# A change to a kernel

A Trainium2 kernel in Tile. Each change is traced through the code before it is run; then its result is given, and at the end why.

## The inputs

From the reference program:

~~~python
D_MODEL = 2048
BATCH = 1
SEQ = 512
DEPTH = 1
M_HEADS = 4
M_DQK = 128
M_DV = 256
M_CHUNK = 128
GATE_CAP = 15.0
A_HEADS = 8
A_DH = 64
A_DV = 2 * A_DH
Q_BLOCK = 128
ROPE_THETA = 10000.0
D_FF = -(-8 * D_MODEL // (3 * 256)) * 256
N_BRANCH = 2
EPS = 1e-6
M_WIDTH = M_HEADS * M_DV
A_WIDTH = A_HEADS * A_DV
SPLIT_SIZES = (M_HEADS * M_DQK, M_HEADS * M_DQK, M_WIDTH, M_WIDTH, 4 * M_HEADS,
               A_HEADS * 2 * A_DH, A_HEADS * 2 * A_DH, A_WIDTH, N_BRANCH * D_MODEL)
D_IN = sum(SPLIT_SIZES)
IN_OFFSETS = tuple(int(o) for o in np.cumsum(SPLIT_SIZES)[:-1])
kernel_name = 'hybrid_mlstm_diffattn_encoder'
_first_inputs = setup_inputs
_narrow_inputs = setup_inputs
~~~

The reference program's inputs, by name, type and shape:

~~~text
x: float32 [1, 512, 2048]
norm1_w: float32 [1, 2048]
w_in: float32 [1, 2048, 10256]
b_igate: float32 [1, 2, 4]
b_fgate: float32 [1, 2, 4]
b_branch_gate: float32 [1, 4096]
mlstm_norm_w: float32 [1, 1024]
lam_q1: float32 [1, 64]
lam_k1: float32 [1, 64]
lam_q2: float32 [1, 64]
lam_k2: float32 [1, 64]
attn_norm_w: float32 [1, 128]
w_branch_m: float32 [1, 1024, 2048]
w_branch_a: float32 [1, 1024, 2048]
w_out: float32 [1, 2048, 2048]
norm2_w: float32 [1, 2048]
w_ffn_in: float32 [1, 2048, 11264]
w_ffn_out: float32 [1, 5632, 2048]
final_norm_w: float32 [2048]
~~~

## The kernel

This version passes the check below. Parts that the changes do not touch are left out, as marked.

~~~python
import math
from contextlib import ExitStack
import numpy as np
import concourse.bacc as bacc
import concourse.bass as bass
import concourse.tile as tile
from concourse import mybir
from concourse.bass_utils import run_bass_kernel_spmd
from concourse.masks import make_identity
F32 = mybir.dt.float32
F32R = mybir.dt.float32r
AF = mybir.ActivationFunctionType
ALU = mybir.AluOpType
AX = mybir.AxisListType
PSUM = bass.MemoryType.PSUM
DRAM = bass.MemoryType.DRAM
P = 128
S = 512
NT = S // P
D = 2048
KD = D // P
DFF = 5632
NFF = DFF // P
NFB = DFF // 512
AH = 8
ADH = 64
ADV = 128
MH = 4
MDK = 128
MDV = 256
MW = MH * MDV
AW = AH * ADV
EPS = 1e-6
CAP = 15.0
LAM_INIT = 0.8 - 0.6 * math.exp(-0.3 * 0)
O_MQ, O_MK, O_MV, O_MO, O_MG = 0, 512, 1024, 2048, 3072
O_AQ, O_AK, O_AV, O_GT = 3088, 4112, 5136, 6160
def _pack(w, cols, kt):
    w = w[:, cols]
    n = w.shape[0] // (kt * P)
    return np.ascontiguousarray(
        w.reshape(n, kt, P, w.shape[1]).transpose(0, 2, 1, 3).reshape(n, P, kt * w.shape[1]))
def _pack7(w, blocks):
    w = w.reshape(w.shape[0] // 512, 2, 2, P, w.shape[1])
    b = np.stack([np.stack([w[..., c:c + 512] for c in lots]) for lots in blocks])
    b = b.transpose(0, 2, 4, 1, 5, 3, 6)
    return np.ascontiguousarray(b.reshape(*b.shape[:5], 1024))
def _cols(*spans):
    return np.concatenate([np.arange(a, a + n) for a, n in spans])
def pack_inputs(inp):
# ... lines 51 to 55 left out
    a["xT"] = np.ascontiguousarray(x.T.reshape(KD, P, S))
    def stack(w, spans, kt):
        return np.concatenate([_pack(w, _cols(*s), kt) for s in spans])
    a["w_aqk"] = stack(w_in, [[(O_AQ + h * 128, 128), (O_AK + h * 128, 128)] for h in range(AH)], 4)
    a["w_mv0"] = stack(w_in, [[(O_MV, 256), (O_MG, 16)]], 2)
# ... lines 61 to 69 left out
    def col(v, n):
        return np.ascontiguousarray(v.reshape(n, P).T)
# ... lines 72 to 87 left out
def build(ctx, tc, a, out):
    nc = tc.nc
    V, A, G, T = nc.vector, nc.scalar, nc.gpsimd, nc.tensor
    const = ctx.enter_context(tc.tile_pool(name="const", bufs=1))
    small = ctx.enter_context(tc.tile_pool(name="small", bufs=4))
    wpool = ctx.enter_context(tc.tile_pool(name="wpool", bufs=3))
    xpool = ctx.enter_context(tc.tile_pool(name="xpool", bufs=16))
    tpool = ctx.enter_context(tc.tile_pool(name="tpool", bufs=39))
    ppool = ctx.enter_context(tc.tile_pool(name="ppool", bufs=4))
    pspool = ctx.enter_context(tc.tile_pool(name="pspool", bufs=8, space=PSUM))
    dpool = ctx.enter_context(tc.tile_pool(name="dpool", bufs=1, space=DRAM))
    def ps(name):
        return pspool.tile([P, 512], F32, tag="ps", name=name)
    def t_(name, dt=F32, shape=(P, 512)):
        return tpool.tile(list(shape), dt, tag="t", name=name)
    def x_(name, dt=F32):
        return xpool.tile([P, 1024], dt, tag="x", name=name)
    def sm(name, n, tag=None, bufs=None):
        return small.tile([P, n], F32, tag=tag or name, name=name, bufs=bufs)
    PAIRS = ((0, 0), (0, 1), (1, 0))
    def mm3(dst, lhs, rhs, first, last, skip=False):
        for i, (l, r) in enumerate(PAIRS):
            T.matmul(dst, lhs[l], rhs[r], start=first and i == 0, stop=last and i == 2,
                     skip_group_check=skip)
    def split(src, hi, lo):
        A.copy(hi, src)
        V.tensor_tensor(lo, src, hi.bitcast(F32), ALU.subtract)
    chunks, pieces, sources, raws, ready = [], [], [], [], []
    AHEAD = 2
    def source(name, src, x=False):
        sources.append((name, src, x))
        return len(sources) - 1
    def piece(name, need, make):
        pieces.append((name, need, make))
    def plain(r, kt):
        def make(name):
            raw = raws[r]
            raws[r] = None
            return parts(name, raw, kt)
        return make
    def parts(name, src, kt):
        n = src.shape[-1]
        hi = wpool.tile([P, n], F32R, tag="hi", name=f"whi_{name}")
        lo = wpool.tile([P, n], F32R, tag="lo", name=f"wlo_{name}")
        split(src, hi, lo)
        return tuple(w.rearrange("p (k c) -> p k c", k=kt) for w in (hi, lo))
    def chunk(name, srcs, kt, cols, body):
        first = len(pieces)
        for i, s_ in enumerate(srcs):
            cuts = range(1) if first or i else range(kt)
            n = kt // len(cuts)
            for k in cuts:
                r = source(f"{name}_{i}{k}", s_[:, k * n * cols:(k + 1) * n * cols])
                piece(f"{name}_{i}{k}", r, plain(r, n))
        chunks.append((name, body(name, iter(range(first, len(pieces))))))
    def load(n):
        while len(raws) <= min(n, len(sources) - 1):
            name, src, x = sources[len(raws)]
            raw = (x_(f"raw_{name}") if x else
                   wpool.tile([P, src.shape[-1]], F32, tag="raw", name=f"raw_{name}", bufs=6))
            nc.sync.dma_start(raw, src)
            raws.append(raw)
    def issue(n):
        while len(ready) <= min(n, len(pieces) - 1):
            name, need, make = pieces[len(ready)]
            load(need + (8 if sources[need][2] is not None else 6))
            ready.append(make(name))
    def take(it):
        n = next(it)
        issue(n + AHEAD)
        w = ready[n]
        ready[n] = None
        return w
    done, tasks, clock = set(), [], [0]
    def later(ns, fn):
        tasks.append((clock[0] + ns, fn))
        tasks.sort(key=lambda t: t[0])
    def tick(ns):
        clock[0] += ns
        while tasks and tasks[0][0] <= clock[0]:
            tasks.pop(0)[1]()
    owed = [0]
    def one():
        name, body = chunks[0]
        step = next(body, None)
        if step is None:
            chunks.pop(0)
            done.add(name)
            return 0
        tick(step)
        return step
    def advance(ns):
        owed[0] += ns
        while owed[0] > 0 and chunks:
            owed[0] -= one()
    def until(ready_):
        while not ready_():
            if chunks:
                one()
            else:
                tasks.pop(0)[1]()
    def upto(name):
        while name not in done:
            one()
    MM = 216
    def proj_a(name, it, act, nk, post, mid=None):
        blk = [ps(f"{name}_b{b}") for b in range(2)]
        kk = g = 0
        while kk < nk:
            w = take(it)
            for k in range(w[0].shape[1]):
# ... lines 199 to 205 left out
            g += 1
        post(blk)
    def proj_b(name, it, mg, lhs, post, step=None):
        if mg:
            banks = [ps(f"{name}_p{t}") for t in range(NT)]
# ... lines 211 to 214 left out
        kk = -1
        while kk < KD - 1:
            w = take(it)
            for k in range(w[0].shape[1]):
                kk += 1
                for t in range(NT):
                    mm3(view[t], lhs(kk, t), [w[0][:, k], w[1][:, k]],
                        kk == 0 and (mg or t % 2 == 0), kk == KD - 1, skip=not mg)
                yield 6 * MM
                if step:
                    step(kk)
        post(view)
    def proj_c(name, it, lhs, start, post):
        start()
        banks = [ps(f"{name}_p{t}") for t in range(NT)]
        kk = 0
        while kk < 8:
            w = take(it)
            for k in range(w[0].shape[1]):
                hi, lo = lhs[kk]
                for t in range(NT):
                    sl = slice(t * P, (t + 1) * P)
                    mm3(banks[t], [hi[:, sl], lo[:, sl]], [w[0][:, k], w[1][:, k]],
                        kk == 0, kk == 7)
                    if t % 2:
                        yield 6 * MM
                work()
                kk += 1
        post(banks)
    BANK = {"Q1": "a", "Q2": "a", "Q6": "b", "Q7": "b", "Q4": "b", "Q5": "c", "Q3": "c"}
    LEFT = {"Q1": "X11", "Q6": "S2", "Q5": "S1", "Q2": "X12", "Q7": "S3", "Q3": "S4", "Q4": "X22"}
    behind = []
    def work(must=False):
        if behind:
            ready_, fn = behind[0]
            while must and not ready_():
                tasks.pop(0)[1]()
            if ready_():
                behind.pop(0)
                fn()
    def seven(name, src, order, forms, post, start=None, plain=None, spare=False,
              during=None):
        first = len(pieces)
        t2, seq = {}, []
        def raw(g, half, lot, n):
            return source(f"{name}_{n}{g}", src(g, half, lot),
                          len(sources) % 2 == 1 if spare else None)
        def t1_make(r11, r12):
            def make(nm):
                V.tensor_tensor(raws[r12], raws[r12], raws[r11], ALU.add)
                return parts(nm, raws[r12], 2)
            return make
        def t2_make(r12, r22, g):
            def make(nm):
                t2[g] = (x_(f"{nm}_t2") if spare else
                         ppool.tile([P, 1024], F32, tag="p", name=f"{nm}_t2"))
                V.tensor_tensor(t2[g], raws[r12], raws[r22], ALU.add)
                return parts(nm, t2[g], 2)
            return make
        def t3_make(r12, r22):
            def make(nm):
                V.tensor_tensor(raws[r12], raws[r12], raws[r22], ALU.add)
                return parts(nm, raws[r12], 2)
            return make
        def t4_make(r21, g):
            def make(nm):
                w = parts(nm, raws[r21], 2)
                V.tensor_tensor(t2[g], t2[g], raws[r21], ALU.add)
                return w
            return make
        def held(get):
            return lambda nm: parts(nm, get(), 2)
        def add(q_, g, need, make, to=None, posts=None):
            piece(f"{name}_{q_}{g}", need, make)
            to = to or [(BANK[q_], LEFT[q_])]
            if posts is None:
                posts = [q_] if g == order[-1] else []
            seq.append((q_, g, to, posts))
        for g in order:
            r = [raw(g, 0, 0, "a"), raw(g, 0, 1, "b"), raw(g, 1, 1, "c")]
            add("Q1", g, r[0], held(lambda r=r: raws[r[0]]))
            add("Q5", g, r[1], t1_make(r[0], r[1]))
            add("Q6", g, r[2], t2_make(r[1], r[2], g))
        for g in order:
            if g != order[-1]:
                r = [raw(g, 1, 0, "d"), raw(g, 1, 1, "f"), raw(g, 0, 1, "e")]
                add("Q2", g, r[0], t4_make(r[0], g))
                add("Q3", g, r[1], held(lambda r=r: raws[r[1]]))
                add("Q7", g, r[2], t3_make(r[2], r[1]))
            else:
                none = None if plain is None else []
                r = [raw(g, 1, 1, "f"), raw(g, 0, 1, "e"), raw(g, 1, 0, "d")]
                add("Q7", g, r[1], t3_make(r[1], r[0]))
                add("Q3", g, r[0], held(lambda r=r: raws[r[0]]), posts=none)
                add("Q2", g, r[2], t4_make(r[2], g), posts=none)
        if plain is not None:
            for n, at, to, posts in (
                    ("W12", (0, 1), [("c", "X11"), ("d", "X21")], []),
                    ("W22", (1, 1), [("c", "X12"), ("d", "X22")], ["D", "Q3"]),
                    ("W11", (0, 0), [("a", "X11"), ("b", "X21")], []),
                    ("W21", (1, 0), [("a", "X12"), ("b", "X22")], ["Q2"])):
                r = raw(plain, *at, n)
                add(n, plain, r, held(lambda r=r: raws[r]), to, posts)
        for g in order:
            add("Q4", g, len(sources) - 1, held(lambda g=g: t2[g]))
        def body(nm, it):
            bank = {k: [ps(f"{nm}_{k}{i}") for i in range(2)] for k in "abc"}
            last = {b_: n for n, (_, _, to, _) in enumerate(seq) for b_, _ in to}
            begun = set()
            for n, (q_, g, to, posts) in enumerate(seq):
                if start and g == order[0]:
                    start(q_)
                w = take(it)
                for b_, f_ in to:
                    if b_ not in bank:
                        bank[b_] = [ps(f"{nm}_{b_}{i}") for i in range(2)]
                    while f_ not in forms(g):
                        work(True)
                    hi, lo = forms(g)[f_]
                    for k in range(2):
                        for i in range(2):
                            sl = slice(i * P, (i + 1) * P)
                            mm3(bank[b_][i], [hi[:, k, sl], lo[:, k, sl]],
                                [w[0][:, k], w[1][:, k]], b_ not in begun and k == 0,
                                n == last[b_] and k == 1, skip=True)
                        yield 6 * MM
                    begun.add(b_)
                    if b_ != to[-1][0]:
                        work()
                for q_ in posts:
                    post(q_, bank)
                if during:
                    during(n)
                work()
        chunks.append((name, body(name, iter(range(first, len(pieces))))))
    def half(name):
        return t_(name).rearrange("p (k c) -> p k c", k=2)
    def fresh(name):
        return {f"X{i}{j}": half(f"{name}_X{i}{j}") for i in (1, 2) for j in (1, 2)}
    def factor(name, n, out, f_, src):
        if n:
            w = x_(f"{name}_{f_}", F32R)
            w = [w[:, :512], w[:, 512:]]
        else:
            w = [t_(f"{name}_{f_}{i}", F32R) for i in "hl"]
        w = tuple(x.rearrange("p (k c) -> p k c", k=2) for x in w)
        split(src, *w)
        out[f_] = w
    def kept(name, g, out, X, place=lambda n: n < 16):
        def s1():
            X["S"] = half(f"{name}_S")
            V.tensor_tensor(X["S"], X["X21"], X["X22"], ALU.subtract)
            factor(name, place(7 * g + 1), out, "S1", X["S"])
        def s2():
            V.tensor_tensor(X["S"], X["S"], X["X11"], ALU.subtract)
            factor(name, place(7 * g + 2), out, "S2", X["S"])
        def s3():
            V.tensor_tensor(X["X21"], X["X11"], X["X21"], ALU.subtract)
            factor(name, place(7 * g + 4), out, "S3", X["X21"])
        def s4():
            V.tensor_tensor(X["S"], X["S"], X["X12"], ALU.add)
            factor(name, place(7 * g + 5), out, "S4", X["S"])
        return ([lambda: factor(name, place(7 * g + 0), out, "X11", X["X11"]), s1, s2],
                [lambda: factor(name, place(7 * g + 3), out, "X12", X["X12"]), s4, s3,
                 lambda: factor(name, place(7 * g + 6), out, "X22", X["X22"])])
    def loaded(name, g, out, src):
        def two(n, fs):
            X = {}
            def load_():
                for f_ in fs:
                    X[f_] = half(f"{name}_{f_}")
                    G.dma_start(X[f_], src[f_].rearrange("p (k c) -> p k c", k=2))
            return load_, [lambda f_=f_, k=7 * g + n + i: factor(name, k < 16, out, f_, X.pop(f_))
                           for i, f_ in enumerate(fs)]
        return two(0, ("X11", "S1", "S2")), two(3, ("X12", "S3", "S4", "X22"))
    def ahead(steps):
        for n, (ld, fns) in enumerate(steps):
            if n == 0 and ld:
                ld()
            nxt = steps[n + 1][0] if n + 1 < len(steps) else None
            def head(fn=fns[0], nxt=nxt):
                if nxt:
                    nxt()
                fn()
            behind.extend([(lambda: True, fn) for fn in [head] + fns[1:]])
    def when(ready_, fns):
        behind.extend([(ready_, fn) for fn in fns])
    ident = const.tile([P, P], F32, name="ident")
    make_identity(nc, ident)
    ones = const.tile([P, P], F32, name="ones")
    G.memset(ones, 1.0)
    ones_r = const.tile([P, P], F32R, name="ones_r")
    V.tensor_copy(ones_r, ones)
    zero = const.tile([P, P], F32, name="zero")
    G.memset(zero, 0.0)
    mhalf = const.tile([P, 16], F32, name="mhalf")
    G.memset(mhalf, -0.5)
    maskf = const.tile([P, P], F32, name="maskf")
    maskb = const.tile([P, P], F32, name="maskb")
# ... lines 414 to 417 left out
    def cload(name, n, bcast=False):
        t = const.tile([P, n], F32, name=f"c_{name}")
        G.dma_start(t, a[name].broadcast_to([P, n]) if bcast else a[name])
        return t
    def pow_rstd(dst, ss, n, width):
        m = sm("pw_in", 16)
        V.tensor_scalar(m[:, :width], ss, 1.0 / n, EPS, ALU.mult, ALU.add)
        G.tensor_tensor(dst, m[:, :width], mhalf[:, :width], ALU.pow)
    def bc_rows(cols, name):
        p = ps(name)
        for t in range(NT):
            dg = small.tile([P, P], F32, tag="diag", name=f"{name}_d{t}", bufs=2)
            V.tensor_scalar(dg, ident, cols[:, t:t + 1], None, ALU.mult)
            T.matmul(p[:, t * P:(t + 1) * P], ones, dg, start=True, stop=True)
        return p
    xs, q, vals, sig, mqk, mval, has, hms = [], {}, {}, {}, {}, {}, [], []
    mixf, h2f, fgf = {}, {}, {}
    rstd1 = const.tile([P, NT], F32, name="rstd1")
    env, pre = {}, {}
    xf = [{} for _ in range(4)]
    mixa = [[dpool.tile([P, 512], F32, name=f"mixa{t}_{c}") for c in range(4)] for t in range(NT)]
    had = [dpool.tile([P, 512], F32, name=f"ha{h}_d") for h in range(AH)]
    mv0d = [dpool.tile([P, 512], F32, name=f"mv0_d{i}") for i in range(2)]
    def rope(p, name, scale, key):
        t = t_(f"{name}_t")
        A.copy(t, p)
        sw = t_(f"{name}_sw")
        for c in range(2):
# ... lines 446 to 448 left out
        def rest():
# ... lines 450 to 457 left out
            for c in range(2):
# ... lines 459 to 461 left out
                if key[1]:
                    G.dma_start(lc[c][oth], lc[c][own])
            later(5000, lambda: q.__setitem__(key, (hc, lc)))
        later(14000 if key[0] == 0 else 9000, rest)
    def qk_chunk(h):
        def post(b):
            rope(b[0], f"q{h}", ADH ** -0.5, (h, 0))
            rope(b[1], f"k{h}", 1.0, (h, 1))
        chunk(f"aqk{h}", [a["w_aqk"][h * 4 + i] for i in range(4)], 4, 256,
              lambda n, it: proj_a(n, it, xs, KD, post))
    def scaled_split(src, scale, hi, lo):
        A.activation(hi, src, AF.Copy, scale=scale)
        V.scalar_tensor_tensor(lo, src, scale, hi.bitcast(F32), ALU.mult, ALU.subtract)
    def v_fetch(p):
        raw = [t_(f"av{p}_{i}") for i in range(2)]
        for t in range(NT):
            G.dma_start(raw[t // 2][:, t % 2 * 256:t % 2 * 256 + 256],
                        pre["av", t, p // 2][:, p % 2 * 256:p % 2 * 256 + 256])
        return raw
    def v_split(p, raw):
        h = [t_(f"av{p}_h{i}", F32R) for i in range(2)]
        l = [t_(f"av{p}_l{i}", F32R) for i in range(2)]
        for i in range(2):
            split(raw[i], h[i], l[i])
        vals[p] = (h, l)
    def pre_chunk(b, key, n, off=None):
        v1, u2, v5 = ([None, None] for _ in range(3))
        bias = []
        nm = f"{key}{n}"
        def start(q_):
            if q_ == "Q2" and off is not None:
                for l in range(2):
                    bias.append(t_(f"{nm}_b{l}"))
                    o = off + n * 1024 + l * 512
                    G.dma_start(bias[l], a["bbr"][:, o:o + 512].broadcast_to([P, 512]))
        def put(t, l, src, dst):
            r = rstd1[:, t:t + 1]
            if off is not None:
                V.scalar_tensor_tensor(dst, src, r, bias[l], ALU.mult, ALU.add)
                A.activation(dst, dst, AF.Sigmoid)
            else:
                A.activation(dst, src, AF.Copy if key == "av" else AF.Sigmoid, scale=r)
            d = dpool.tile([P, 512], F32, name=f"{nm}_d{t}{l}")
            nc.scalar.dma_start(d, dst)
            pre[key, t, 2 * n + l] = d
        def post(q_, bank):
            a_, b_, c_ = (bank[k] for k in "abc")
            for i in range(2):
                if q_ == "Q1":
                    v1[i] = t_(f"{nm}_v1{i}")
                    A.copy(v1[i], a_[i])
                elif q_ == "Q5":
                    v5[i] = t_(f"{nm}_v5{i}")
                    V.tensor_tensor(v5[i], c_[i], v1[i], ALU.subtract)
                elif q_ == "Q6":
                    u2[i] = t_(f"{nm}_u2{i}")
                    V.tensor_tensor(u2[i], b_[i], v1[i], ALU.add)
                elif q_ == "Q7":
                    V.tensor_tensor(v5[i], v5[i], b_[i], ALU.subtract)
                    put(2 + i, 1, v5[i], v5[i])
                elif q_ == "Q3":
                    V.tensor_tensor(u2[i], c_[i], u2[i], ALU.subtract)
                    put(i, 1, u2[i], u2[i])
                elif q_ == "Q2":
                    put(i, 0, a_[i], t_(f"{nm}_c{i}"))
                else:
                    V.tensor_tensor(v1[i], b_[i], v1[i], ALU.add)
                    put(2 + i, 0, v1[i], v1[i])
        seven(nm, lambda g, h_, l: a["w_pre"][b, g, h_, l], range(4), lambda g: xf[g], post,
              start, during=xagain if b == 5 else None)
    def ba_chunk(c):
        gt = []
        def start():
            for t in range(NT):
                gt.append(t_(f"ga{c}_{t}"))
                G.dma_start(gt[t], pre["ga", t, c])
        def post(banks):
            for t in range(NT):
                V.tensor_tensor(gt[t], banks[t], gt[t], ALU.mult)
                G.dma_start(mixa[t][c], gt[t])
        chunk(f"ba{c}", [a["w_ba"][c * 4 + i] for i in range(4)], 2, 512,
              lambda n, it: proj_c(n, it, has, start, post))
    def bm_chunk(c):
        gt, ma = [], []
        def start():
            for t in range(NT):
                gt.append(t_(f"gm{c}_{t}"))
                G.dma_start(gt[t], pre["gm", t, c])
            for t in range(NT):
                ma.append(t_(f"mixa{c}_{t}"))
                G.dma_start(ma[t], mixa[t][c])
        def post(banks):
            X = {}
            for t in range(NT):
                V.tensor_tensor(gt[t], banks[t], gt[t], ALU.mult)
                V.tensor_tensor(gt[t], gt[t], ma[t], ALU.add)
                if t % 2:
                    later(1500 + 1500 * t, lambda t=t: turned(f"mix{c}", gt[t - 1:t + 1], 0, X,
                                                              t // 2, None))
            mixf[c] = {}
            one, two = kept(f"mix{c}", c, mixf[c], X, lambda n: n < 8 or n >= 21)
            when(lambda: len(X) >= 4, one + two)
        chunk(f"bm{c}", [a["w_bm"][c * 4 + i] for i in range(4)], 2, 512,
              lambda n, it: proj_c(n, it, hms, start, post))
    def mqk_chunk(h):
        def post(b):
            r = []
            for i, sc in ((0, 1.0), (1, MDK ** -0.5)):
                t = t_(f"mqk{h}_t{i}")
                V.scalar_tensor_tensor(t, b[i], sc, env["rbc"], ALU.mult, ALU.mult)
                hh, ll = t_(f"mqk{h}_h{i}", F32R), t_(f"mqk{h}_l{i}", F32R)
                split(t, hh, ll)
                r.append((hh, ll))
            mqk[h] = r
        chunk(f"mqk{h}", [a["w_mqk"][h * 4 + i] for i in range(4)], 4, 256,
              lambda n, it: proj_a(n, it, xs, KD, post))
    def mv_first():
        def post(view):
            g = sm("g_raw", 64, bufs=1)
            env["g"] = g
            for i in range(2):
                raw = t_(f"mv0_{i}")
                for t in range(2):
                    A.copy(raw[:, t * 256:(t + 1) * 256], view[2 * i + t][:, :256])
                    V.tensor_copy(g[:, (2 * i + t) * 16:(2 * i + t + 1) * 16],
                                  view[2 * i + t][:, 256:272])
                G.dma_start(mv0d[i], raw)
        def lhs(kk, t):
            f_ = xf[kk // 4][f"X{t // 2 + 1}{kk % 2 + 1}"]
            sl = slice(t % 2 * P, t % 2 * P + P)
            return [p_[:, kk % 4 // 2, sl] for p_ in f_]
        chunk("mv0", [a["w_mv0"][i] for i in range(8)], 2, 272,
              lambda n, it: proj_b(n, it, True, lhs, post, lambda kk: work()))
    def mv_split(h, view):
        vh = ppool.tile([P, NT, 258], F32R, tag="p", name=f"mvh{h}")
        vl = ppool.tile([P, NT, 258], F32R, tag="p", name=f"mvl{h}")
        V.tensor_copy(vh[:, :, 256:258], ones[:, 0:8].rearrange("p (t c) -> p t c", c=2))
        V.tensor_copy(vl[:, :, 256:258], zero[:, 0:8].rearrange("p (t c) -> p t c", c=2))
        for t in range(NT):
            scaled_split(view[t][:, :256], rstd1[:, t:t + 1], vh[:, t, 0:256], vl[:, t, 0:256])
        mval[h] = (vh, vl)
    def mv_chunk(h):
        def lhs(kk, t):
            return [p_[:, t * P:(t + 1) * P] for p_ in xs[kk]]
        def post(view):
            mv_split(h, view)
            while h == MH - 1 and len(has) < AH:
                ha_split()
        def step(kk):
            if kk % 2 == 0:
                ha_fetch()
            elif kk > 4:
                ha_split()
        chunk(f"mv{h}", [a["w_mv"][(h - 1) * 4 + i] for i in range(4)], 4, 256,
              lambda n, it: proj_b(n, it, False, lhs, post, step if h == MH - 1 else None))
    haraw = []
    def ha_fetch():
        if len(haraw) < AH:
            haraw.append(t_(f"har{len(haraw)}"))
            G.dma_start(haraw[-1], had[len(haraw) - 1])
    def half_split(name, src, out):
        hl = x_(name, F32R)
        split(src, hl[:, :512], hl[:, 512:])
        out.append((hl[:, :512], hl[:, 512:]))
    def ha_split():
        if len(has) < AH:
            half_split(f"hahl{len(has)}", haraw[len(has)], has)
    x1d = [[dpool.tile([P, 512], F32, name=f"x1d{t}_{c}") for c in range(4)] for t in range(NT)]
    def added(nm, n, src, final, plain=False):
        x = {}
        def tile_(q, i):
            x[q, i] = t_(f"{nm}_x{q}{i}")
            return x[q, i]
        def place(q, i):
            return (i if q < 20 else 2 + i), 2 * n + (q - 1) % 10
        def fetch(q, i):
            G.dma_start(x[q, i], src(*place(q, i)), accum_op=ALU.add)
        def end(q, i):
            t, c = place(q, i)
            final(t, c, x[q, i])
        def post(q_, bank):
            a_, b_, c_ = (bank[k] for k in "abc")
            for i in range(2):
                if q_ == "Q1":
                    for q, sc in ((22, -1.0), (12, -1.0), (21, 1.0)):
                        A.activation(tile_(q, i), a_[i], AF.Copy, scale=sc)
                    fetch(21, i)
                elif q_ == "Q5":
                    V.tensor_tensor(x[22, i], x[22, i], c_[i], ALU.add)
                    G.dma_start(tile_(11, i), src(*place(11, i)))
                elif q_ == "Q6":
                    V.tensor_tensor(x[12, i], x[12, i], b_[i], ALU.subtract)
                elif q_ == "Q7":
                    V.tensor_tensor(x[22, i], x[22, i], b_[i], ALU.subtract)
                    if not plain:
                        fetch(22, i)
                        later(8000, lambda i=i: end(22, i))
                elif q_ == "D":
                    V.tensor_tensor(x[22, i], x[22, i], bank["d"][i], ALU.add)
                    fetch(22, i)
                    later(8000, lambda i=i: end(22, i))
                elif q_ == "Q3":
                    V.tensor_tensor(x[12, i], x[12, i], c_[i], ALU.add)
                    fetch(12, i)
                    later(8000, lambda i=i: end(12, i))
                elif q_ == "Q2":
                    V.tensor_tensor(x[11, i], x[11, i], a_[i], ALU.add)
                    end(11, i)
                else:
                    V.tensor_tensor(x[21, i], x[21, i], b_[i], ALU.add)
                    end(21, i)
        return post
    def turned(nm, src, cols, out, i, keep, scale=None):
        for j in (1, 2):
            f_ = f"X{i + 1}{j}"
            tp = ps(f"{nm}_T{i}{j}")
            for k in range(2):
                kk = 2 * k + j - 1
                for t in range(2):
                    T.transpose(tp[:, k * 256 + t * P:k * 256 + (t + 1) * P],
                                src[t][:, cols + kk * P:cols + (kk + 1) * P], ident)
            out[f_] = half(f"{nm}_{f_}")
            tv = tp.rearrange("p (k c) -> p k c", k=2)
            if scale is None:
                A.copy(out[f_], tv)
            else:
                for k in range(2):
                    kk = 2 * k + j - 1
                    A.activation(out[f_][:, k], tv[:, k], AF.Copy, scale=scale(kk))
            if keep and f_ in keep:
                nc.scalar.dma_start(keep[f_].rearrange("p (k c) -> p k c", k=2), out[f_])
        if keep and "S1" in keep and len(out) == 4:
            def sum_(f_, to, l, r, op):
                V.tensor_tensor(to, l, r, op)
                nc.sync.dma_start(keep[f_].rearrange("p (k c) -> p k c", k=2), to)
            S = half(f"{nm}_S1")
            sum_("S1", S, out["X21"], out["X22"], ALU.subtract)
            sum_("S3", out["X21"], out["X11"], out["X21"], ALU.subtract)
            sum_("S2", out["X11"], S, out["X11"], ALU.subtract)
            sum_("S4", out["X12"], out["X12"], out["X11"], ALU.add)
    def spilled(nm, fs=tuple(LEFT.values())):
        return {f_: dpool.tile([P, 512], F32, name=f"{nm}_{f_}d") for f_ in fs}
# ... lines 704 to 707 left out
    def wo_chunk(n):
        def final(t, c, x):
            G.dma_start(x1d[t][c], x)
            j = t_(f"x1j{t}_{c}")
            A.activation(j, x, AF.Square, accum_out=ss2p[:, t * 4 + c:t * 4 + c + 1])
            x1[t, c] = x
            i = t // 2
            if (2 * i, c) in x1 and (2 * i + 1, c) in x1:
                pair = [x1.pop((2 * i + k, c)) for k in range(2)]
                later(2000, lambda: turned(f"h2{c}", pair, 0, h2X[c], i,
                                           h2d[c] if n == 0 else None,
                                           lambda kk: n2w[:, c * 4 + kk:c * 4 + kk + 1]))
        def start(q_):
            if n == 1 and q_ == "Q2":
                for g in range(4):
                    h2f[g] = {}
                p0, p1 = (loaded(f"h2{c}", c, h2f[c], h2d[c]) for c in range(2))
                p2, p3 = (kept(f"h2{c}", c, h2f[c], h2X[c]) for c in (2, 3))
                ahead([p0[0], p1[0], p0[1]])
                for c, p in ((3, p3), (2, p2)):
                    when(lambda c=c: len(h2X[c]) >= 4, p[0])
                when(lambda: True, [p1[1][0]] + p1[1][1])
                when(lambda: True, p3[1] + p2[1])
        seven(f"wo{n}", lambda g, h_, l: a["w_out"][n, g, h_, l], range(4), lambda g: mixf[g],
              added(f"wo{n}", n, lambda t, c: a["x"][t][:, c * 512:(c + 1) * 512], final), start)
    def rstd2():
        ss2 = sm("ss4", NT, bufs=2)
        V.tensor_reduce(ss2, ss2p.rearrange("p (t c) -> p t c", c=4), AX.X, ALU.add)
        r = const.tile([P, NT], F32, name="rstd2")
        pow_rstd(r, ss2, D, NT)
        r2 = const.tile([P, NT], F32, name="rstd2s")
        V.tensor_tensor(r2, r, r, ALU.mult)
        env["r"], env["r2"] = r, r2
    fgd = [spilled(f"fg{j}") for j in range(NFB - 1)]
    fgd.append(spilled(f"fg{NFB - 1}", ("X11", "X12", "X21", "X22")))
    def fi_chunk(j):
        v1, u2, v5, s1 = ([None, None] for _ in range(4))
        X = {}
        def gated(t, g_, up, sg):
            V.scalar_tensor_tensor(up, g_, env["r2"][:, t:t + 1], up, ALU.mult, ALU.mult)
            V.tensor_tensor(up, up, sg, ALU.mult)
        def post(q_, bank):
            a_, b_, c_ = (bank[k] for k in "abc")
            if q_ == "Q7" and j == 0:
                rstd2()
            for i in range(2):
                if q_ == "Q1":
                    v1[i] = t_(f"fv1_{j}_{i}")
                    A.copy(v1[i], a_[i])
                elif q_ == "Q5":
                    v5[i] = t_(f"fv5_{j}_{i}")
                    V.tensor_tensor(v5[i], c_[i], v1[i], ALU.subtract)
                elif q_ == "Q6":
                    u2[i] = t_(f"fu2_{j}_{i}")
                    V.tensor_tensor(u2[i], b_[i], v1[i], ALU.add)
                elif q_ == "Q7":
                    V.tensor_tensor(v5[i], v5[i], b_[i], ALU.subtract)
                elif q_ == "Q3":
                    V.tensor_tensor(u2[i], c_[i], u2[i], ALU.subtract)
                elif q_ == "Q2":
                    s1[i] = t_(f"fs_{j}_{i}")
                    A.activation(s1[i], a_[i], AF.Sigmoid, scale=env["r"][:, i:i + 1])
                    gated(i, a_[i], u2[i], s1[i])
                else:
                    V.tensor_tensor(v1[i], b_[i], v1[i], ALU.add)
                    sg = t_(f"fs_{j}_{2 + i}")
                    A.activation(sg, v1[i], AF.Sigmoid, scale=env["r"][:, 2 + i:3 + i])
                    gated(2 + i, v1[i], v5[i], sg)
            if q_ == "Q2":
                later(5000, lambda: turned(f"fg{j}", u2, 0, X, 0, fgd[j]))
            elif q_ == "Q4":
                later(8000, lambda: turned(f"fg{j}", v5, 0, X, 1, fgd[j]))
        def start(q_):
            if q_ == "Q4" and j == NFB - 1:
                stream()
        order = (0, 1, 3, 2) if j == 0 else range(4)
        seven(f"fi{j}", lambda g, h_, l: a["w_ffi"][j, g, h_, l], order, lambda g: h2f[g], post,
              start)
    ss3p = sm("ss3p", 16, bufs=1)
    GR = range(NFB - 1)
    def stream():
        need = [(g, f_) for g in GR for f_ in ("X11", "S1", "S2")]
        need += [(g, f_) for g in GR[:-1] for f_ in ("X12", "S4", "S3")]
        need += [(GR[-1], f_) for f_ in ("S3", "S4", "X12")]
        need += [(NFB - 1, f_) for f_ in ("X11", "X21", "X12", "X22")]
        need += [(g, "X22") for g in GR]
        need = [(n, *gf) for n in range(2) for gf in need]
        got = {}
        def fetch(n):
            if n < len(need):
                _, g, f_ = need[n]
                got[n] = half(f"fs{g}_{f_}")
                G.dma_start(got[n], fgd[g][f_].rearrange("p (k c) -> p k c", k=2))
        def make(n):
            fetch(n + 4)
            m, g, f_ = need[n]
            factor(f"fs{m}_{g}", False, fgf[m, g], f_, got.pop(n))
        for n in range(4):
            fetch(n)
        for m, g, _ in need:
            fgf[m, g] = {}
        when(lambda: True, [lambda n=n: make(n) for n in range(len(need))])
    def fo_chunk(n):
        def final(t, c, x):
            j = t_(f"x2j{t}_{c}")
            A.activation(j, x, AF.Square, accum_out=ss3p[:, t * 4 + c:t * 4 + c + 1])
            mine = fin.setdefault(t, [])
            mine.append((c, x))
            if len(mine) < 4:
                later(0 if n else 30000, lambda: V.tensor_tensor(x, x, env["fnw"][c], ALU.mult))
                tick(0)
                return
            ss = sm("ss1", 1)
            V.tensor_reduce(ss, ss3p[:, t * 4:t * 4 + 4], AX.X, ALU.add)
            r = sm("rstd3", 1)
            pow_rstd(r, ss, D, 1)
            for k, (c, x) in enumerate(mine):
                if k == 3:
                    V.scalar_tensor_tensor(x, x, r, env["fnw"][c], ALU.mult, ALU.mult)
                elif k == 2:
                    V.tensor_scalar(x, x, r, None, ALU.mult)
                else:
                    A.activation(x, x, AF.Copy, scale=r)
                (nc.sync if k > 1 else nc.scalar).dma_start(
                    out[t][:, c * 512:(c + 1) * 512], x)
        def start(q_):
            if q_ == "Q4" and n == 0:
                env["fnw"] = [t_(f"fnw{c}") for c in range(4)]
                for c in range(4):
                    G.dma_start(env["fnw"][c],
                                a["fnw"][:, c * 512:(c + 1) * 512].broadcast_to([P, 512]))
        seven(f"fo{n}", lambda g, h_, l: a["w_ffo"][n, g, h_, l], GR, lambda g: fgf[n, g],
              added(f"fo{n}", n, lambda t, c: x1d[t][c], final, True), start, NFB - 1, True)
    fin = {}
    def attn(h):
        qh = q.pop((h, 0))[0]
        kh, kl = q.pop((h, 1))
        vp = vals[h // 2]
        hp = ps(f"ha{h}")
        pT = {}
        pr = {}
        def scores(qt):
            sl = slice(qt * P, (qt + 1) * P)
            nm, lsum, pc = sm("nm", 2), sm("lsum", 2), []
            for c in range(2):
                sc = ps(f"s{h}_{qt}_{c}")
                T.matmul(sc, qh[c][:, sl], kh[c], start=True, stop=False)
                T.matmul(sc, qh[c][:, sl], kl[c], start=False, stop=True)
                V.tensor_reduce(nm[:, c:c + 1], sc, AX.X, ALU.max, negate=True)
                e = t_(f"e{h}_{qt}_{c}")
                A.activation(e, sc, AF.Exp, bias=nm[:, c:c + 1], accum_out=lsum[:, c:c + 1])
                pc.append(e)
            tick(4 * MM)
            r = sm("rl", 2)
# ... lines 862 to 866 left out
        def turn(qt):
            if qt % 2 == 0:
                pT[qt // 2] = [ppool.tile([P, NT, 256], F32R, tag="p", name=f"pT{n}{h}_{qt}")
                               for n in "hl"]
            tp = ps(f"tp{h}_{qt}")
            src = pr.pop(qt)
            for kt in range(NT):
                T.transpose(tp[:, kt * P:(kt + 1) * P], src[:, kt * P:(kt + 1) * P], ident)
            sl = slice((qt % 2) * P, (qt % 2 + 1) * P)
            th, tl = pT[qt // 2]
            split(tp.rearrange("p (k q) -> p k q", k=NT), th[:, :, sl], tl[:, :, sl])
        def values(pair):
            th, tl = pT.pop(pair)
            for kt in range(NT):
                o = (kt % 2) * 256 + (h % 2) * P
                mm3(hp[:, pair * 256:(pair + 1) * 256],
                    [vp[0][kt // 2][:, o:o + P], vp[1][kt // 2][:, o:o + P]],
                    [th[:, kt], tl[:, kt]], kt == 0, kt == NT - 1)
        scores(0)
        advance(FILL)
# ... lines 887 to 899 left out
        hr = t_(f"hr{h}")
        A.copy(hr, hp)
        sq = t_(f"hsq{h}")
        V.tensor_tensor(sq, hr, hr, ALU.mult)
        sqh, sql = t_(f"hsh{h}", F32R), t_(f"hsl{h}", F32R)
        split(sq, sqh, sql)
        def norm1():
            st = ps(f"hss{h}")
            T.matmul(st, ones_r, sqh, start=True, stop=False)
            T.matmul(st, ones_r, sql, start=False, stop=True)
            ss, rs = sm("hsum", NT), sm("hrs", NT)
            V.tensor_tensor(sq.rearrange("p (t q) -> p t q", t=NT),
# ... lines 912 to 915 left out
            def norm2():
                o = t_(f"hn{h}")
                V.scalar_tensor_tensor(o, bc_rows(rs, f"hbc{h}"), anw8, hr, ALU.mult, ALU.mult)
                G.dma_start(had[h], o)
                ha.append(h)
            later(5200, norm2)
        later(6500, norm1)
    gnat = const.tile([P, 64], F32, name="gnat")
    negm_d = dpool.tile([8, S], F32, name="negm_d")
    def gates():
# ... lines 926 to 929 left out
        A.activation(g, g, AF.Tanh, scale=1.0 / CAP)
# ... lines 931 to 936 left out
        A.activation(e, ab, AF.Exp, scale=-1.0)
# ... lines 938 to 948 left out
        V.scalar_tensor_tensor(pl, pl, 2.0, z, ALU.mult, ALU.mult)
        V.tensor_scalar(ab, u, 0.0, None, ALU.min)
        V.tensor_tensor(pl, ab, pl, ALU.subtract)
        plg = pl.rearrange("p (t d y h) -> p t d y h", t=NT, d=2, y=2)
        advance(8000)
        rr = []
        for d in range(2):
            for y in range(2):
# ... lines 957 to 961 left out
                V.tensor_copy(r, tp[0:4])
                rr.append(r)
        on = t_("gone", shape=(4, 512))
        V.memset(on, 1.0)
# ... lines 966 to 968 left out
        for d in range(2):
# ... lines 970 to 972 left out
            V.tensor_tensor_scan(b[:, ::st], on, fr[:, ::st], 0.0, ALU.mult, ALU.add)
            V.tensor_tensor(ir, ir, b, ALU.subtract)
            m = t_(f"gm{d}", shape=(4, 512))
            V.tensor_tensor_scan(m[:, ::st], ir[:, ::st], zr, 0.0, ALU.max, ALU.max)
            V.tensor_tensor(b, b, m, ALU.add)
            V.tensor_scalar(b, b, -1.0, 87.0, ALU.mult, ALU.min)
            em = t_(f"ge{d}", shape=(4, 512))
            A.activation(em, b, AF.Exp)
            V.tensor_scalar(m, m, -1.0, None, ALU.mult)
            G.dma_start(negm_d[d * 4:d * 4 + 4], m)
            nat.append((ir, em))
        advance(16000)
        gn = ps("gnat_p")
# ... lines 986 to 991 left out
    def acol(d, h, t):
        o = d * 16 + t * 4 + h
        return gnat[:, o:o + 1]
    def ecol(d, h, t):
        o = 32 + d * 16 + t * 4 + h
        return gnat[:, o:o + 1]
    def mlstm(h):
        (qh, ql), (kh, kl) = mqk.pop(h)
        v = mval.pop(h)
        mo = [t_(f"mo{h}_{i}") for i in range(2)]
        for t in range(NT):
            G.dma_start(mo[t // 2][:, t % 2 * 256:t % 2 * 256 + 256],
                        pre["mo", t, h // 2][:, h % 2 * 256:h % 2 * 256 + 256])
        nm = []
        for d in range(2):
            m = t_(f"nM{h}_{d}")
            G.dma_start(m, negm_d[d * 4 + h:d * 4 + h + 1, :].broadcast_to([P, S]))
            nm.append(m)
        parts = [[], []]
        for i in range(NT):
# ... lines 1012 to 1073 left out
    n1w = const.tile([P, KD], F32, name="c_n1w")
    nc.sync.dma_start(n1w, a["n1w"])
    xraw, xX = [], []
    def xload(again=False):
        k = len(xraw)
        if k < (2 if again else 1) * KD:
            xraw.append(t_(f"xraw{k}"))
            nc.sync.dma_start(xraw[k], a["xT"][k % KD])
    def xfactors(g):
        X, out, nm = xX[g], xf[g], f"x{g}"
        def s1():
            X["S"] = half(f"{nm}_S")
            V.tensor_tensor(X["S"], X["X21"], X["X22"], ALU.subtract)
            factor(nm, False, out, "S1", X["S"])
        def s2():
            V.tensor_tensor(X["S"], X["S"], X["X11"], ALU.subtract)
            factor(nm, False, out, "S2", X["S"])
        def s34():
            V.tensor_tensor(X["X21"], X["X11"], X["X21"], ALU.subtract)
            V.tensor_tensor(X["X12"], X["X12"], X["S"], ALU.add)
        return ([s1, s2, s34], [lambda: factor(nm, False, out, "S4", X["X12"]),
                                lambda: factor(nm, True, out, "S3", X["X21"])])
    def xagain(n):
        if n >= 11:
            xload(True)
        if n >= 13:
            xsplit()
    def xsplit():
        k = len(xs)
        if k < KD:
            hl = x_(f"xs{k}", F32R)
            h, l = hl[:, :512], hl[:, 512:]
            scaled_split(xraw[KD + k], n1w[:, k:k + 1], h, l)
            xs.append((h, l))
# ... lines 1108 to 1138 left out
    anw8 = const.tile([P, 1], F32, name="anw8")
# ... lines 1140 to 1156 left out
    lam = const.tile([P, 2], F32, name="lam")
    nlam = const.tile([P, 1], F32, name="nlam")
# ... lines 1159 to 1202 left out
    FILL = 5600
# ... lines 1204 to 1219 left out
    def hm_split():
        while len(hms) < len(hm):
            half_split(f"hmhl{len(hms)}", hm[len(hms)], hms)
# ... lines 1223 to 1232 left out
def kernel(**inputs):
    arrays = pack_inputs(inputs)
    nc = bacc.Bacc("TRN2", target_bir_lowering=False, num_devices=1,
                   dynamic_dma_scratch_size=4096)
    a = {n: nc.dram_tensor(f"in_{n}", v.shape, mybir.dt.from_np(v.dtype), kind="ExternalInput").ap()
         for n, v in arrays.items()}
    out = nc.dram_tensor("out", (NT, P, D), F32, kind="ExternalOutput").ap()
    with tile.TileContext(nc) as tc:
        with ExitStack() as ctx:
            build(ctx, tc, a, out)
    r = run_bass_kernel_spmd(nc, [{f"in_{n}": v for n, v in arrays.items()}], core_ids=[0])
    return r.results[0]["out"].reshape(1, S, D)
~~~

## The check

Each version is built for the chip and then run in the instruction-level simulator with its race detector on. The run must end, and the outputs must be finite and agree with the reference within bounds. A version can fail by a data race, a semaphore race, a deadlock, NaN or inf, wrong values, a read of memory that it has not written, or a refusal by the build. The simulator fills memory that was never written with NaN and refuses most reads of bytes that still belong to an earlier tile. Tile gives a tile its slot at its first write; tiles of one tag take their slots in the order in which the code first writes them, while other ready work may be reordered; a deadlock over slots is found when the kernel is built. The race detector takes semaphore waits and drains, with what follows from them, as order. Queue order serves between TensorE's matmuls and transposes, except in the row-tile case below; on another engine it does not order a compute instruction's write after an earlier compute instruction's read, whatever the distance. It also counts as data races, when nothing orders them, two engines on one PSUM bank and 32-partition quadrant, reads included; two matmuls from different row tiles of one tiling mode into one bank and quadrant; and two Pool instructions in which different Q7 cores both read or both write the same 16 partitions, the cores being counted from each operand's start partition. A wait on an engine's compute instruction covers its earlier compute instructions. Most reads of SBUF or PSUM bytes last written under another tensor's name are refused, padding included.

## Change 1, to the kernel above

~~~diff
--- before.py
+++ after.py
@@ -128,9 +128,12 @@
     def parts(name, src, kt):
         n = src.shape[-1]
         hi = wpool.tile([P, n], F32R, tag="hi", name=f"whi_{name}")
-        lo = wpool.tile([P, n], F32R, tag="lo", name=f"wlo_{name}")
-        split(src, hi, lo)
-        return tuple(w.rearrange("p (k c) -> p k c", k=kt) for w in (hi, lo))
+        A.copy(hi, src)
+        def low():
+            lo = wpool.tile([P, n], F32R, tag="lo", name=f"wlo_{name}")
+            V.tensor_tensor(lo, src, hi.bitcast(F32), ALU.subtract)
+            return tuple(w.rearrange("p (k c) -> p k c", k=kt) for w in (hi, lo))
+        return low
     def chunk(name, srcs, kt, cols, body):
         first = len(pieces)
         for i, s_ in enumerate(srcs):
@@ -147,6 +150,16 @@
                    wpool.tile([P, src.shape[-1]], F32, tag="raw", name=f"raw_{name}", bufs=6))
             nc.sync.dma_start(raw, src)
             raws.append(raw)
+    region = []
+    def written():
+        if not region:
+            region.append(ctx.enter_context(tc.manual_schedule()))
+    def behindhand(fn):
+        if region:
+            later(2000, fn)
+        else:
+            fn()
+    lows = [0]
     def issue(n):
         while len(ready) <= min(n, len(pieces) - 1):
             name, need, make = pieces[len(ready)]
@@ -155,6 +168,9 @@
     def take(it):
         n = next(it)
         issue(n + AHEAD)
+        while lows[0] < min(len(ready), n + (2 if region else 3)):
+            ready[lows[0]] = ready[lows[0]]()
+            lows[0] += 1
         w = ready[n]
         ready[n] = None
         return w
@@ -244,7 +260,11 @@
     BANK = {"Q1": "a", "Q2": "a", "Q6": "b", "Q7": "b", "Q4": "b", "Q5": "c", "Q3": "c"}
     LEFT = {"Q1": "X11", "Q6": "S2", "Q5": "S1", "Q2": "X12", "Q7": "S3", "Q3": "S4", "Q4": "X22"}
     behind = []
+    used = [0]
+    low_parts = []
     def work(must=False):
+        if low_parts:
+            low_parts.pop(0)()
         if behind:
             ready_, fn = behind[0]
             while must and not ready_():
@@ -318,12 +338,17 @@
         for g in order:
             add("Q4", g, len(sources) - 1, held(lambda g=g: t2[g]))
         def body(nm, it):
+            if nm == "wo0":
+                written()
             bank = {k: [ps(f"{nm}_{k}{i}") for i in range(2)] for k in "abc"}
             last = {b_: n for n, (_, _, to, _) in enumerate(seq) for b_, _ in to}
             begun = set()
+            met = set()
             for n, (q_, g, to, posts) in enumerate(seq):
                 if start and g == order[0]:
                     start(q_)
+                used[0] += len({(g, f_) for _, f_ in to} - met)
+                met |= {(g, f_) for _, f_ in to}
                 w = take(it)
                 for b_, f_ in to:
                     if b_ not in bank:
@@ -342,7 +367,7 @@
                     if b_ != to[-1][0]:
                         work()
                 for q_ in posts:
-                    post(q_, bank)
+                    behindhand(lambda q_=q_: post(q_, bank))
                 if during:
                     during(n)
                 work()
@@ -358,20 +383,31 @@
         else:
             w = [t_(f"{name}_{f_}{i}", F32R) for i in "hl"]
         w = tuple(x.rearrange("p (k c) -> p k c", k=2) for x in w)
-        split(src, *w)
-        out[f_] = w
+        A.copy(w[0], src)
+        def low():
+            V.tensor_tensor(w[1], src, w[0].bitcast(F32), ALU.subtract)
+            out[f_] = w
+        if region:
+            low_parts.append(low)
+        else:
+            low()
+    def flush():
+        while low_parts:
+            low_parts.pop(0)()
     def kept(name, g, out, X, place=lambda n: n < 16):
         def s1():
             X["S"] = half(f"{name}_S")
             V.tensor_tensor(X["S"], X["X21"], X["X22"], ALU.subtract)
             factor(name, place(7 * g + 1), out, "S1", X["S"])
         def s2():
+            flush()
             V.tensor_tensor(X["S"], X["S"], X["X11"], ALU.subtract)
             factor(name, place(7 * g + 2), out, "S2", X["S"])
         def s3():
             V.tensor_tensor(X["X21"], X["X11"], X["X21"], ALU.subtract)
             factor(name, place(7 * g + 4), out, "S3", X["X21"])
         def s4():
+            flush()
             V.tensor_tensor(X["S"], X["S"], X["X12"], ALU.add)
             factor(name, place(7 * g + 5), out, "S4", X["S"])
         return ([lambda: factor(name, place(7 * g + 0), out, "X11", X["X11"]), s1, s2],
@@ -779,6 +815,7 @@
                 later(8000, lambda: turned(f"fg{j}", v5, 0, X, 1, fgd[j]))
         def start(q_):
             if q_ == "Q4" and j == NFB - 1:
+                used[0] = -4
                 stream()
         order = (0, 1, 3, 2) if j == 0 else range(4)
         seven(f"fi{j}", lambda g, h_, l: a["w_ffi"][j, g, h_, l], order, lambda g: h2f[g], post,
@@ -806,7 +843,8 @@
             fetch(n)
         for m, g, _ in need:
             fgf[m, g] = {}
-        when(lambda: True, [lambda n=n: make(n) for n in range(len(need))])
+        for n in range(len(need)):
+            when(lambda n=n: n < used[0] + 5, [lambda n=n: make(n)])
     def fo_chunk(n):
         def final(t, c, x):
             j = t_(f"x2j{t}_{c}")
~~~

### Trace

1. Hunks in order.
 - `parts`: hi copied at once (tag "hi", 3 slots); lo (tag "lo", 3 slots) moves into a returned closure `low`.
 - `written`, `behindhand`, `lows`: enter `tc.manual_schedule()` once; posts go through `later(2000, fn)` once the region is open.
 - `take`: runs closures in order up to `n + 1` (region) or `n + 2`.
 - `work`: pops one of `low_parts` first.
 - `body`: calls `written()` at wo0, counts `used`, defers `post` (PSUM banks a, b, c, d).
 - `factor`: the region defers the low half and `out[f_] = w`; `flush` runs in s2 and s4.
 - fi start: `used[0] = -4`; `stream` gates `make(n)` by `n < used[0] + 5`.

2. Is `ready[n]` always a pair when `take` returns it? `issue(n + AHEAD)` appends closures up to n+2; the loop runs `lows[0]` to at least n+1. At n=0 in the region it would convert 0 and 1, and entry 2 is converted at n=1. At the last n, `min(len(ready), ...)` stops at the end. Every piece maker ends in `parts`, and `t4_make` returns its `w`. Closed.

3. Does anything overwrite a source between hi and lo? Q1's low reads `raws[a]`; the following Q5 add writes `raws[r12]` and only reads a. Q5's low reads r12, and Q6 writes `t2[g]`, not r12. Q2's maker adds raw d into `t2[g]`; the pending low reads d. Q6's low on `t2[g]` comes one take after its hi: for four groups the last Q6 is piece 11, and its own `t2[3]` is changed at piece 23. Q7 writes raw e only, while Q3 holds f. No source changes under a pending subtract.

4. Weight slots: at take(n), hi n+2 is written, and tiles n, n+1, n+2 fill the 3 slots; n-1's matmuls are already issued. In the region lo holds at most n and n+1. The raw tag: `load(need + 6)` asks for a seventh tile of 6 slots before the piece's own reads. That DMA sits on the sync queue, and the reads that free its slot are on ScalarE and VectorE. Those reads use raws loaded earlier on the sync queue, so no cycle forms if order is kept per engine. What `manual_schedule` requires beyond that is not printed, so this is a risk and not a finding.

5. Does a late post read a bank that a later group has already added to? Each Q piece yields twice, 1296 each, so a post queued at clock c fires after the next piece's second yield (2592 ≥ 2000). With four groups: Q1 ends at piece 9, read after piece 10; bank a is next written by Q2 at piece 12. Q5 (c) ends at 10, read after 11; Q3 writes c at 13. Q6 (b) ends at 11, read after 12; Q7 writes b at 14. Q7 ends at 21, read after 22; Q4 writes b at 24. Q3 (22) and Q2 (23) have no later writer. The margins are one piece at the least, and all come out right.

6. The fo chunks: Q7 is piece 57, read after 58; b is next written by W11 at 62. W22 (61) queues "D" and "Q3", which read d and c; W11 and W21 write a and b. W21 (63) queues Q2, reading a; Q4 writes b only. Banks hold the sums the posts expect.

7. PSUM slots at a chunk border: the old Q4 post fires after the next chunk's first piece, so old b (2 banks) overlaps new a (2). Old a was read after piece 24 and old c after 23. `turned` takes 2 more later, beside 6: eight in all. In fo, a to d take eight at piece 60, when no `turned` is due. This fits.

8. Factor lows. s1 splits `X["S"]`, and s2 overwrites it; `flush()` stands before that subtract. s4 also flushes before writing S. s3 overwrites X21, whose only earlier readers in `kept` are the direct subtracts. X11 and X12 are not overwritten there. `loaded` pops X, but the closure keeps `src`. The in-place values are safe.

9. Can `while f_ not in forms(g): work(True)` empty `tasks` on a gate that only `used` opens? After `used[0] = -4`, fi10's four Q4 pieces add one each, ending at 0. Their works make needs 0 to 3. In fo0 piece 0 makes 4 and piece n makes n+4, with the prior low popped; need n is therefore present at its piece. Each pass counts 30 + 27 + 3 + 4 + 10 = 74 new keys: W12 and W22 add two each, W11 and W21 none, matching `need`. W12 has two works for its two factors. The extra works at W11 stop at need 68 with `used` 64. If a factor n were missing, the head would be at most n+1, which is below n+6, so ready. The forced pop never meets a closed gate.

10. tpool, 39 slots, in fo1 at its fullest: factors for five needs 10, fetched halves 5, fnw 4, kept fo0 tiles 8, fo1 tiles 8: 35, plus a square scratch. The gate keeps this lead below that of the old `lambda: True`. In wo0 the mix factors outside xpool are 13 pairs, 26, plus 8 x tiles, with `turned` tiles replacing x tiles as pairs are popped: about 35 to 37. In xpool, at wo1 piece 12, seven mix tiles are freed and one is spare; ten h2 factors come by piece 21, with three more freed by piece 14. Each slot awaited is freed by matmuls written earlier.

11. Are late posts still ahead of readers of DRAM? wo0's Q4 post fires in wo1's first piece, then `turned` after 2000 writes `h2d`; `loaded` first reads it at wo1 piece 12. fi10's last `turned` runs around fo0 piece 4; its forms are fetched from need 60 on, near piece 52. fi0 needs h2X[2] at piece 9, filled about piece 2, and `work(True)` forces the tasks if late. Program order is right in each.

12. `final` now runs inside a task and calls `tick(0)`. The nested loop runs the `later(0, ...)` product at the current clock before the fourth column arrives. For fo0 the 30000 delay puts the product after `env["fnw"]` is set at Q4. The columns keep their order in `mine`.

13. The last post: fo1's Q4 post is queued after piece 73 and no piece follows. If nothing empties `tasks`, `out[2]` and `out[3]` would stay unwritten. The closing lines are left out; `until` pops tasks once `chunks` is empty, which fits such a drain but does not prove it.

14. Engines: copy on ScalarE and subtract on VectorE are the old operations on the same SBUF operands, only apart. Both read src, and later writers of src are tracked by Tile, which places the waits.

15. Weighing: no printed line gives wrong values, an unordered access or a slot cycle. The riskiest new access is the delayed read of bank b by Q6's post, closed by its firing after piece 12 while Q7 writes b at 14. Remaining risks are a build deadlock from `manual_schedule` on the raw look-ahead, and the unseen final drain. The forecast is a pass.

Verdict before the run: it passes the check (chance of passing: 62 in 100).

### Result

The version passed the check. It also gave the right result on a Trainium2 chip.

## Why change 1 passed

A near version deadlocked:

~~~text
DeadlockException: Deadlock detected!
Tile fs1_4_X22h_22380 (needed by I-22382, InstTensorCopy from kernel.py::382) is waiting for a slot of tag 't' of pool 'tpool' (bufs=39); all of that tag's slots are held by fnw2_20595, fnw3_20596, fo0_x110_19665, fo0_x111_19668, fo0_x120_19628, fo0_x121_19635, fo0_x210_19630, fo0_x211_19637, fo0_x220_19626, fo0_x221_19633, fo1_x110_21619, fo1_x111_21622, fo1_x120_21582, fo1_x121_21589, fo1_x210_21584, fo1_x211_21591, fo1_x220_21580, fo1_x221_21587, fs1_0_X22h_22289, fs1_0_X22l_22290, fs1_10_X11h_22197, fs1_10_X11l_22198, fs1_10_X12h_22244, fs1_10_X12l_22245, fs1_10_X21h_22221, fs1_10_X21l_222 [cut]
[cut]
~~~

From that version to this one:

~~~diff
--- before.py
+++ after.py
@@ -261,4 +261,5 @@
     LEFT = {"Q1": "X11", "Q6": "S2", "Q5": "S1", "Q2": "X12", "Q7": "S3", "Q3": "S4", "Q4": "X22"}
     behind = []
+    used = [0]
     low_parts = []
     def work(must=False):
@@ -343,7 +344,10 @@
             last = {b_: n for n, (_, _, to, _) in enumerate(seq) for b_, _ in to}
             begun = set()
+            met = set()
             for n, (q_, g, to, posts) in enumerate(seq):
                 if start and g == order[0]:
                     start(q_)
+                used[0] += len({(g, f_) for _, f_ in to} - met)
+                met |= {(g, f_) for _, f_ in to}
                 w = take(it)
                 for b_, f_ in to:
@@ -812,4 +816,5 @@
         def start(q_):
             if q_ == "Q4" and j == NFB - 1:
+                used[0] = -4
                 stream()
         order = (0, 1, 3, 2) if j == 0 else range(4)
@@ -839,5 +844,6 @@
         for m, g, _ in need:
             fgf[m, g] = {}
-        when(lambda: True, [lambda n=n: make(n) for n in range(len(need))])
+        for n in range(len(need)):
+            when(lambda n=n: n < used[0] + 5, [lambda n=n: make(n)])
     def fo_chunk(n):
         def final(t, c, x):
~~~

The easiest break was tag 't', with 39 slots, where fo1 meets the W pieces. Each W piece has two works, because `if b_ != to[-1][0]: work()` adds one. X11, X21, X12 and X22 of group 10 must also live from W12 and W22 until W11 and W21.

The near version queued every `make` with `when(lambda: True, ...)`. Four extra works in fo0 left its lead at eight needs. At W12's first work in fo1 it made `fs1_4_X22`, need 68. Recounted from the code, the holders are fnw2 and fnw3 (2), the fo0 and fo1 x tiles (16), factors of needs 60 to 67 (16) and halves 68 to 72 (5). That is 39, so the hi tile waits for slots that only later-written instructions free, first W11's matmuls on X11. If each engine keeps the written order, those wait in turn: W11's low weight half comes on VectorE after this factor's own low half, which W12's second work pops. The message names that tile and most of this set; its cut hides the rest.

`when(lambda n=n: n < used[0] + 5, ...)` ties makes to uses, with `met` keeping W11 and W21 from counting again. In fo0 W12's first work makes need 64 and W11's first makes need 68, so fo0 ends with a lead of five needs, not eight. In fo1 W12's first work therefore makes need 65, and need 68 comes at W22's second work. By the same count 39 slots are held there, so its hi still waits for X11's; but both weight halves of W11 are written by then, so W11 can run and free them.

The slot rule comes from the message and the check's text. Tile found the deadlock while building, so the near version gave no program; the passing version was also right on the chip.

The trace in hindsight. Steps 9 and 10 decided it: 9 counted the gate correctly for fo0, stopping "at need 68 with `used` 64", but did not carry the lead of five into fo1.

Step 10 is false: "factors for five needs 10" and "fnw 4", summing to 35. At W22's second work in fo1 needs 60 to 67 hold 16 factor tiles; only fnw2 and fnw3 remain, as the near message shows. With 5 halves and 16 x tiles 39 slots are held, and need 68's hi is the fortieth tile. So "Each slot awaited is freed by matmuls written earlier" is false too: this hi waits for W11's matmuls, written after it. The step missed that group 10's factors are used twice.

Step 15 names bank b as the riskiest access; the near run puts the risk in tag 't'.

Step 4 left `manual_schedule` open and step 13 rested on the left-out final drain. The result settles both for this version: it built, and the outputs agreed.

To carry over. When factors are made ahead in a fixed order, count makes against uses for pieces that do two works, and count slots where a factor stays live for a second use, as group 10's does here.
